# A change to a kernel

A Trainium2 kernel in raw Bass. Each change is traced through the code before it is run; then its result is given, and at the end why.

## The inputs

From the reference program:

~~~python
D_MODEL = 1024
BATCH = 1
SEQ = 512
DEPTH = 2
N_EVEN = (DEPTH + 1) // 2
N_ODD = DEPTH // 2
EPS = 1e-6
ROPE_THETA = 10000.0
BLOCK = 128
A_HEADS = 8
A_KV_HEADS = 2
A_GROUP = A_HEADS // A_KV_HEADS
A_HEAD_DIM = D_MODEL // 16
A_WINDOW = 128
A_WIDTH = A_HEADS * A_HEAD_DIM
A_KV_WIDTH = A_KV_HEADS * A_HEAD_DIM
B_WIDTH = D_MODEL // 2
POOL_WINDOWS = (2, 4, 8, 16)
B_GROUPS = len(POOL_WINDOWS)
B_GROUP_DIM = B_WIDTH // B_GROUPS
EVEN_IN = A_WIDTH + 2 * A_KV_WIDTH + B_WIDTH
C_HEADS = 8
C_NOPE = 64
C_ROPE = 32
C_VDIM = 64
C_Q_RANK = D_MODEL // 4
C_KV_RANK = D_MODEL // 8
C_WIDTH = C_HEADS * C_VDIM
D_WIDTH = D_MODEL // 2
D_BLOCKS = 8
D_BLOCK_DIM = D_WIDTH // D_BLOCKS
CONV_WIDTH = 4
LRU_C = 8.0
ODD_IN = C_Q_RANK + C_KV_RANK + C_ROPE + 2 * D_WIDTH
D_FF = 4 * D_MODEL
F32 = jnp.float32
DEPTH_2 = 1
PLE_DIM = 256
D_MIX = D_MODEL
HEAD_DIM = 64
RMS_EPS = 1e-6
CONV_W = D_MIX // 4
CONV_K = 3
NSA_HEADS = 6
NSA_KV_HEADS = 2
NSA_GROUP = NSA_HEADS // NSA_KV_HEADS
def setup_inputs(seed=0):
    out = dict(first_inputs(seed))
    for name, value in second_inputs(seed + 1).items():
        if name != "x":
            out[name + "_2"] = value
    return out
def setup_inputs(seed=0):
    import zlib
    import numpy as np
    out = dict(_drawn_inputs(seed))
    spreads = {}
    factors = {'e_norm_mix': 4.451,
     'e_sink': 8.0,
     'e_pool_scale': 4.474,
     'o_norm_mix': 3.407,
     'o_g_cq': 8.0,
     'o_g_ckv': 8.0,
     'o_conv_b': 10.306,
     'o_lru_ba': 64.0,
     'o_lru_bx': 64.0,
     'final_norm': 7.958,
     'conv_b_2': 28.294,
     'norm_mlp': 6.632,
     'norm_mix_2': 5.162,
     'cmp_pe_2': 23.27,
     'p_2': 8.0,
     'w_ple_gate_2': 8.0,
     'w_ple_proj_2': 8.0}
    for name, (base, spread) in spreads.items():
        noise = np.random.default_rng([zlib.crc32(name.encode()), seed]).standard_normal(out[name].shape)
        drawn = base * np.exp(spread * noise) if base else spread * noise
        out[name] = __import__('jax').numpy.asarray(drawn.astype(out[name].dtype))
    for name, factor in factors.items():
        out[name] = (out[name] * factor).astype(out[name].dtype)
    return out
~~~

## The kernel

This version passes the check below. Parts that the changes do not touch are left out, as marked.

~~~python
from contextlib import ExitStack
import concourse.bass as bass
import numpy as np
from concourse import mybir
F32 = mybir.dt.float32
F32R = mybir.dt.float32r
ALU = mybir.AluOpType
ACT = mybir.ActivationFunctionType
AX = mybir.AxisListType.X
P = 128
SEQ = 512
D = 1024
KT = D // P
TT = SEQ // P
FF = 4 * D
SUBS = 8
RING = 4
EPS = 1e-6
NEG = -1e30
EVEN_HEADS, EVEN_GROUP = 8, 4
LRU_C = 8.0
MLA_HEADS, NOPE, ROPE = 8, 64, 32
NSA_R, HD = 3, 64
CMP_BLOCK, CMP_STRIDE = 32, 16
# ... lines 25 to 34 stand in the diff
TILE0, SUB0, NTILES = {}, {}, {}
_t = _s = 0
for _name, _n, _k in STAGES:
    TILE0[_name], SUB0[_name], NTILES[_name] = _t, _s, _n
# ... lines 39 to 44 left out
    for name, tiles, k in STAGES:
# ... lines 46 to 72 left out
NORMS = [("even", 8), ("mlp0", 8), ("odd", 8), ("cq", 2), ("ckv", 1), ("mlp1", 8), ("final", 16),
         ("mix2", 0), ("out", 8)]
NORM, SQ0, NORM_TILES = {}, {}, dict(NORMS)
_t = 0
for _i, (_name, _n) in enumerate(NORMS):
    NORM[_name], SQ0[_name] = _i, _t
# ... lines 79 to 86 left out
    at, out = 0, {}
# ... lines 88 to 105 left out
def program(nc, x_t, stream, params, consts, ropes, invcnt, p_t, out_t):
    with ExitStack() as ctx:
        def sb(name, shape, dt=F32):
            return ctx.enter_context(nc.sbuf_tensor(name, shape, dt))
        def sem(name):
            return ctx.enter_context(nc.semaphore(name))
# ... lines 112 to 124 stand in the diff
        con = sb("con", [P, NCONST])
        par = sb("par", [P, NPARAM])
        negm = sb("negm", [P, 96])
        den = sb("den", [P, 96])
        rden = sb("rden", [P, 96])
        gates = sb("gates", [P, TT * 32])
        small = sb("small", [P, 16, 8])
        std = sb("std", [P, len(NORMS), TT])
        rtok = sb("rtok", [P, len(NORMS), TT])
# ... lines 134 to 136 left out
        bank = [ctx.enter_context(nc.psum_tensor(f"bank{i}", [P, SEQ], F32)) for i in range(8)]
        raw_in = [sem(f"raw_in{i}") for i in range(RING)]
        hi_made, lo_made, block_used = sem("hi_made"), sem("lo_made"), sem("block_used")
        acc_full, z_ready = sem("acc_full"), sem("z_ready")
        split_hi, split_lo = sem("split_hi"), sem("split_lo")
        sq_ready, sq_used = sem("sq_ready"), sem("sq_used")
        std_ready, rtok_ready, rms_full, rms_ready = sem("std_ready"), sem("rtok_ready"), sem("rms_full"), sem("rms_ready")
        x_in = [sem(f"x_in{m}") for m in range(KT)]
        par_in, con_in, rope_in, inv_in, p_in = (sem(s) for s in ("par_in", "con_in", "rope_in", "inv_in", "p_in"))
        rot_full, roped = sem("rot_full"), sem("roped")
        turned, v_tok = sem("turned"), sem("v_tok")
        s_full, masked, sink_put, exp_done = sem("s_full"), sem("masked"), sem("sink_put"), sem("exp_done")
        p_ready, pt_full, pt_ready, pv_done = sem("p_ready"), sem("pt_full"), sem("pt_ready"), sem("pv_done")
        o_out = sem("o_out")
# ... lines 151 to 157 stand in the diff
        log_den, lse_ready, lse_full, lse_exp = sem("log_den"), sem("lse_ready"), sem("lse_full"), sem("lse_exp")
        ls_max, ple_sig = sem("ls_max"), sem("ple_sig")
        vstep, y_ready, stored = sem("vstep"), sem("y_ready"), sem("stored")
        def c(name, lo=0, hi=None):
            a, b = CCOL[name]
            return con[:, a + lo:(b if hi is None else a + hi)]
        def g(name, i=0, n=1):
            return par[:, PCOL[name][0] + i:PCOL[name][0] + i + n]
        ident = c("ident")
# ... lines 167 to 170 left out
        z0, z1, z2 = Z(0), Z(1), Z(2)
        splits = {}
        def place(name, op, first, n):
            for i in range(n):
# ... lines 175 to 184 stand in the diff
            return ap.rearrange("p (a r) -> p r a", r=r)
        def residues(ap, r):
            return ap.rearrange("p (r a) -> p r a", r=r)
        def unit(u, family):
            if family == "even":
                lo, hi, b = u["lo"], u["hi"], slice(64 * u["g"], 64 * u["g"] + 64)
                off = P * (lo - u["qt"] + 1)
                return dict(q=z0(u["j"])[b, P * u["qt"]:P * (u["qt"] + 1)], k=z0(4)[b, P * lo:P * hi], n=P * (hi - lo),
                            mask=c("band", off, off + P * (hi - lo)), scale=HD ** -0.5, sink=4 * u["g"] + u["j"],
                            v=[z0(5)[:, P * t + 64 * u["g"]:P * t + 64 * u["g"] + 64] for t in range(lo, hi)],
                            out=(64 * u["g"], P * u["qt"]), gate=None)
# ... lines 196 to 204 stand in the diff
                qt, br = u["qt"], u["branch"]
                n = N_CMP if br == 0 else P * (qt + 1)
                col = 32 * qt + 9 * u["g"] + 3 * u["r"] + br
                return dict(q=z2(8 + u["r"])[b, P * qt:P * (qt + 1)], n=n,
                            k=cmpk[b, 0:N_CMP] if br == 0 else z2(11 + 2 * br)[b, 0:n],
                            mask=c("cmpmask", 32 * qt, 32 * qt + N_CMP) if br == 0 else c("causal", 640 - n, 640),
                            scale=HD ** -0.5, sink=None,
# ... lines 212 to 256 left out
        def _(pe):
            seen = {"split": 0}
            def need_split(name, i):
                n = SPLIT0[name] + i + 1
                if n > seen["split"]:
                    pe.wait_ge(split_lo, n)
                    seen["split"] = n
# ... lines 264 to 283 left out
            def linear(name, operand, n=SEQ, subs=None, after=None, headed=0):
                t0, s, ntiles = TILE0[name], SUB0[name], NTILES[name]
                nsub = {a: k for a, _, k in STAGES}[name]
                count = subs or (lambda i: nsub)
                end = s + sum(count(i) for i in range(ntiles))
                s += SUBS * headed
                for i in range(headed, ntiles):
                    t = t0 + i
                    if t >= 4:
                        pe.wait_ge(z_ready, t - 3)
                    for k in range(count(i)):
                        if s % SUBS == 0:
                            pe.wait_ge(lo_made, s // SUBS + 1)
                        hi, lo = operand(i, k)
                        mm = product(bank[4 + t % 4][:, 0:n], s // SUBS % RING, s % SUBS, hi, lo, k == 0, k == count(i) - 1)
                        s += 1
                        if (s % SUBS == 0 or s == end) and k < count(i) - 1:
                            mm.then_inc(block_used, 1)
                    mm.then_inc(acc_full, 1)
                    if after:
                        after(i)
            def split_operand(name):
                def operand(i, k):
                    need_split(name, k)
                    return splits[name, k]
                return operand
            def norm_sums(name, tiles=None):
                for m in range(NORM_TILES[name]) if tiles is None else tiles:
# ... lines 312 to 318 stand in the diff
                pe.wait_ge(rtok_ready, NORM[name] + 1)
# ... lines 320 to 337 stand in the diff
                    if turn_count[0] >= 2:
                        pe.wait_ge(v_tok, turn_count[0] - 1)
                    for t in range(TT):
# ... lines 341 to 350 stand in the diff
                            pe.wait_ge(masked, gu - 1)
                        pe.matmul(bank[2 + step % 2][:, 0:u["n"]], u["q"], u["k"], start=True, stop=True).then_inc(s_full, 1)
                    i = step - TURN_LAG
                    if 0 <= i < n:
# ... lines 355 to 358 left out
                        for a in range(0, u["n"], P):
                            w = min(P, u["n"] - a)
                            mm = pe.transpose(bank[4 + i % 2][0:w, a:a + P], probs(i, SEQ)[:, a:a + w], ident)
                        mm.then_inc(pt_full, 1)
# ... lines 363 to 380 left out
            def mlp(layer):
# ... lines 382 to 399 left out
                def down(i, j, first, last):
                    pe.wait_ge(lo_made, RING * i + (b1 + j + 1))
                    pe.wait_ge(mlp_lo, RING * i + (layer * FF // P + j + 1))
                    for m in range(KT):
                        if first and m == 4:
                            pe.wait_ge(z_ready, t1)
                        mm = product(bank[m][:, :], (b1 + j) % RING, m, mlp_op[:, 0, j % 2, :], mlp_op[:, 1, j % 2, :], first, last)
                        if last:
                            mm.then_inc(acc_full, 1)
                    if not last:
                        mm.then_inc(block_used, 1)
# ... lines 411 to 414 left out
                        down(i, j, False, False)
                for j in range(RING):
                    down(FF // P // RING - 1, j, False, j == RING - 1)
            pe.wait_ge(con_in, 16)
# ... lines 419 to 425 stand in the diff
            pe.wait_ge(v_tok, 1)
            pe.wait_ge(z_ready, TILE0["eout"])
            attention("even")
            linear("eout", lambda i, k: (need_split("pooled" if k >= 4 else "eattn", k % 4),
                                         splits["pooled" if k >= 4 else "eattn", k % 4])[1],
                   after=behind("mlp0"))
            mlp(0)
            pe.wait_ge(z_ready, TILE0["oin"])
# ... lines 434 to 455 stand in the diff
            mlp(1)
            pe.wait_ge(z_ready, TILE0["zin"])
            head("zin", "mix2", "final")
            norm_spread("final")
            norm_spread("mix2")
            def at_zin(n):
                if n == 8:
                    pe.wait_ge(silu_made, 1)
                    for t in range(TT):
                        mm = pe.transpose(bank[0][:, 32 * t:32 * (t + 1)], z2(17)[0:32, P * t:P * (t + 1)],
                                          ident[0:32, 0:32])
                    mm.then_inc(gates_turned, 1)
# ... lines 468 to 517 left out
        def _(act):
            prepared = [0]
            def prepare(n):
                while prepared[0] <= min(n, NBLOCKS - 1):
                    b = prepared[0]
                    act.wait_ge(raw_in[b % RING], 16 * (b // RING + 1))
                    if b >= RING:
                        what, count = BLOCK_END[b - RING]
                        act.wait_ge(acc_full if what == "tile" else block_used, count)
                    nc.scalar.activation(w_hi[:, b % RING, :], raw[:, b % RING, :], ACT.Copy).then_inc(hi_made, 1)
                    prepared[0] += 1
            def prepare_stage(name):
                i = [s[0] for s in STAGES].index(name)
                end = SUB0[STAGES[i + 1][0]] if i + 1 < len(STAGES) else NBLOCKS * SUBS
                prepare(end // SUBS - 1 + RING - 1)
            def hi_of(name, i, src, scale=1.0):
                nc.scalar.activation(splits[name, i][0], src, ACT.Copy, scale=scale).then_inc(split_hi, 1)
            def square(name, m, src, scale=1.0):
                q = SQ0[name] + m
                if q >= 2:
                    act.wait_ge(sq_used, q - 1)
# ... lines 539 to 545 stand in the diff
                    if stage:
                        prepare(SUB0[stage] // SUBS + m + RING - 1)
                    ready(m)
                    square(name, m, x[:, m, :])
                    if gain:
                        hi_of(name, m, x[:, m, :], g(gain, m))
# ... lines 552 to 561 stand in the diff
                        if u["sink"] is not None:
                            act.wait_ge(sink_put, gu + 1)
                        if step >= 4:
                            act.wait_ge(pt_full, gu - 3)
                        w = u["n"] + (u["sink"] is not None)
                        nc.scalar.activation(probs(step, w), tmp[:, step % 2, 0:w], ACT.Exp,
                                             bias=negm[:, step:step + 1], scale=-1.0,
                                             accum_out=den[:, step:step + 1]).then_inc(exp_done, 1)
                    i = step - TURN_LAG
                    if 0 <= i < n:
                        u, gu = units[i], u0 + i
                        act.wait_ge(pt_full, gu + 1)
                        if i >= 2:
                            act.wait_ge(pv_done, gu - 1)
                        w, m = (u["n"] + P - 1) // P * P, min(P, u["n"])
                        nc.scalar.activation(tmp[0:m, 4 + i % 2, 0:w], bank[4 + i % 2][0:m, 0:w],
                                             ACT.Copy).then_inc(pt_ready, 1)
                    for k in groups_after(family, step):
                        evacuate(k)
# ... lines 581 to 649 left out
            for i in range(4):
                act.wait_ge(z_ready, TILE0["pool"] + i + 1)
                hi_of("pooled", i, z0(10 + i))
            def even_out(k):
                if k == 0:
                    act.wait_ge(acc_full, TILE0["pool"] + 4)
                group_done("even", k)
                hi_of("eattn", k, bank[(GROUP0["even"] + k) % 2][:, :])
            attention("even", even_out)
            act.dma_start(rope[:, :, :], ropes[1]).then_inc(rope_in, 16)
# ... lines 660 to 694 stand in the diff
            prepare_stage("ukn")
            prepare_stage("uv")
# ... lines 697 to 710 stand in the diff
            for m in range(KT):
                act.wait_ge(z_ready, TILE0["down1"] + m + 1)
                square("final", 2 * m, x[:, m, :])
# ... lines 714 to 716 left out
            act.wait_ge(src_ready, 14)
            nc.scalar.activation(std[:, NORM["mix2"], :], small[:, 11, 0:TT], ACT.Sqrt, bias=c("eps"),
                                 scale=1.0 / D).then_inc(std_ready, 1)
# ... lines 720 to 769 left out
        def _(dve):
            steps = [0]
            def mark(ins):
                ins.then_inc(vstep, 1)
                steps[0] += 1
                return steps[0]
            def step(ins):
                dve.wait_ge(vstep, mark(ins))
            TTn, TS, STT = nc.vector.tensor_tensor, nc.vector.tensor_scalar, nc.vector.scalar_tensor_tensor
            def lo_of(name, i, src, scale=None):
                e = SPLIT0[name] + i
                dve.wait_ge(split_hi, e + 1)
                hi, lo = splits[name, i]
                if scale is None:
                    return TTn(lo, src, hi.bitcast(F32), ALU.subtract).then_inc(split_lo, 1)
                return STT(lo, src, scale, hi.bitcast(F32), ALU.mult, ALU.subtract).then_inc(split_lo, 1)
            def spread(name, slot=0, then=None, gain=None):
                k = NORM[name]
                dve.wait_ge(std_ready, k + 1)
                if gain is None:
                    nc.vector.reciprocal(rtok[:, k, :], std[:, k, :]).then_inc(rtok_ready, 1)
                else:
                    step(nc.vector.reciprocal(small[:, 9, 0:TT], std[:, k, :]))
                    TTn(rtok[:, k, :], small[:, 9, 0:TT], gain, ALU.mult).then_inc(rtok_ready, 1)
                if then:
# ... lines 795 to 801 stand in the diff
                    if ready:
                        ready(m)
                    lo_of(name, m, x[:, m, :], g(gain, m))
                spread(name)
            def taken(name, i):
                t = TILE0[name] + i
                dve.wait_ge(acc_full, t + 1)
                return bank[4 + t % 4]
            def scaled(name, i, out, slot=0, m=P):
                src = taken(name, i)
                TTn(out[0:m, :], src[0:m, :], rms[0:m, slot, :], ALU.mult).then_inc(z_ready, 1)
            def residual(name):
# ... lines 814 to 838 stand in the diff
                        inverted = mark(nc.vector.reciprocal(rden[:, i:i + 1], den[:, i:i + 1]))
                    if s < n:
                        u, gu = units[s], u0 + s
                        if s >= 2:
                            dve.wait_ge(exp_done, gu - 1)
                        if u["sink"] is not None:
                            col = small[:, 13, u["sink"]:u["sink"] + 1]
                            nc.vector.tensor_copy(tmp[:, s % 2, u["n"]:u["n"] + 1], col).then_inc(sink_put, 1)
                        dve.wait_ge(s_full, gu + 1)
                        nc.vector.tensor_tensor_reduce(
                            tmp[:, s % 2, 0:u["n"]], bank[2 + s % 2][:, 0:u["n"]], u["mask"], -u["scale"],
                            3e38 if u["sink"] is None else col, ALU.add, ALU.min, negm[:, s:s + 1]).then_inc(masked, 1)
# ... lines 851 to 886 left out
            def cut_conv(out, src, taps, w, bias, done=None):
                at = [i for i, s in enumerate(taps) if s == 0][0]
                step(TS(out, src, w(at), bias, ALU.mult, ALU.add))
                others = [i for i, s in enumerate(taps) if s]
                for i in others:
                    a, b = max(0, -taps[i]), SEQ - max(0, taps[i])
                    ins = STT(out[:, a:b], src[:, a + taps[i]:b + taps[i]], w(i), out[:, a:b], ALU.mult, ALU.add)
                    if done is not None and i == others[-1]:
                        ins.then_inc(done, 1)
                    else:
                        step(ins)
            def log_decay():
# ... lines 899 to 911 left out
                TS(small[:, 14, :], small[:, 9, :], -LRU_C, None, ALU.mult).then_inc(sp_made, 1)
                TS(small[:, 15, :], small[:, 9, :], -LRU_C / 2, None, ALU.mult).then_inc(sp_made, 1)
            dve.wait_ge(par_in, 16)
            TS(small[:, 13, :], g("sink", 0, 8), -1.0, None, ALU.mult)
            norm("even", "g_even", lambda m: dve.wait_ge(x_in[m], 16))
            log_decay()
# ... lines 918 to 924 stand in the diff
            for grp in range(4):
                u = z0(6 + grp)
                dve.wait_ge(z_ready, TILE0["ein"] + 6 + grp + 1)
                if grp:
                    dve.wait_ge(src_ready, grp)
                else:
                    dve.wait_ge(roped, 5)
# ... lines 932 to 946 left out
            for i in range(4):
                src = taken("pool", i)
                TS(z0(10 + i), src[:, :], g("pool_scale", i), None, ALU.mult).then_inc(z_ready, 1)
            for i in range(4):
                lo_of("pooled", i, z0(10 + i))
            def even_out(k):
                src = group_bank("even", k)
                lo_of("eattn", k, src[:, :])
            dve.wait_ge(src_ready, 4)
            attention("even", even_out)
            residual("eout")
# ... lines 958 to 1019 stand in the diff
            mlp(1)
            def second_norm():
                first = rtok[:, NORM["final"], :]
                step(TTn(small[:, 11, 4:8], first, first, ALU.mult))
                TTn(small[:, 11, 0:TT], small[:, 11, 4:8], bank[0][:, TT:2 * TT], ALU.mult).then_inc(src_ready, 1)
# ... lines 1025 to 1028 left out
            def code_positions():
                for i in range(4):
                    kv, half = i // 2, i % 2
# ... lines 1032 to 1137 left out
def sub_blocks(w, cols=None):
    k, _ = w.shape
    if cols is not None:
        wide = np.zeros((k, len(cols)), w.dtype)
        there = np.asarray(cols) >= 0
        wide[:, there] = w[:, np.asarray(cols)[there]]
        w = wide
    m = w.shape[1]
    if m % P:
        w = np.concatenate([w, np.zeros((k, P - m % P), w.dtype)], axis=1)
    return w.reshape(k // P, P, -1, P).transpose(2, 0, 1, 3)
# ... lines 1149 to 1154 left out
def padded(blocks):
    blocks = blocks.reshape(-1, P, P)
    short = -len(blocks) % SUBS
    return np.concatenate([blocks, np.zeros((short, P, P), blocks.dtype)]) if short else blocks
def heads(n_pairs, stride, offset=0, dh=64):
    return [offset + dh * (j + stride * s) + i for j in range(n_pairs) for s in range(2) for i in range(dh)]
def weight_stream(a):
    span = lambda lo, n: list(range(lo, lo + n))
    out = []
    ein = heads(4, 4) + span(512, 768)
    out.append(padded(sub_blocks(a["e_w_in"][0], ein)))
    out.append(padded(a["e_w_pool"][0]))
    rows = heads(4, 4) + span(512, 512)
    out.append(padded(sub_blocks(a["e_w_out"][0][rows])))
    def mlp(layer):
        out.append(padded(sub_blocks(a["w_mlp1"][layer])))
# ... lines 1171 to 1182 stand in the diff
    out.append(padded(sub_blocks(a["o_w_ukv"][0], ukn)))
    uv = [P * h + 64 + i for h in range(MLA_HEADS) for i in range(64)]
    out.append(padded(sub_blocks(a["o_w_ukv"][0], uv)))
    out.append(padded(sub_blocks(a["o_w_out"][0])))
# ... lines 1187 to 1191 left out
    tiles = sub_blocks(a["w_in_2"][0], zin)[ZIN]
# ... lines 1193 to 1199 left out
    gate, proj = sub_blocks(a["w_ple_gate_2"][0]), sub_blocks(a["w_ple_proj_2"][0])
    out.append(padded(np.concatenate([gate, proj], axis=1)))
# ... lines 1202 to 1205 left out
    tiles = lambda v: v.reshape(-1, P).T
    pe = a["cmp_pe_2"][0].transpose(2, 0, 1).reshape(HD, 2 * CMP_BLOCK)
    w2 = pair_diagonal(a["cmp_w2_2"][0])
    bias = np.stack([a["o_lru_ba"][0], a["o_lru_bx"][0]], axis=1)
# ... lines 1210 to 1216 left out
    return np.ascontiguousarray(np.concatenate([parts[n].reshape(P, w) for n, w in PARAM_COLS], axis=1))
# ... lines 1218 to 1226 left out
    rot = np.zeros((2, P, P))
    for first, half, which in ((0, 32, 0), (64, 32, 0), (64, 16, 1)):
# ... lines 1229 to 1237 left out
    return np.concatenate([parts[k].reshape(P, w) for k, w in CONST_COLS], axis=1).astype(np.float32)
# ... lines 1239 to 1241 left out
    for layer, first, half, n in ((0, 0, 32, 4), (1, 64, 16, 2)):
# ... lines 1243 to 1266 left out
~~~

## The check

Each version is built for the chip and then run in the instruction-level simulator with its race detector on. The run must end, and the outputs must be finite and agree with the reference within bounds. A version can fail by a data race, a semaphore race, a deadlock, NaN or inf, wrong values, a read of memory that it has not written, or a refusal by the build. The simulator fills memory that was never written with NaN and refuses most reads of bytes that still belong to an earlier tile.

## Change 1, to the kernel above

~~~diff
--- before.py
+++ after.py
@@ -25,10 +25,12 @@
 N_CMP = (SEQ - CMP_BLOCK) // CMP_STRIDE + 1
 DILATIONS = (1, 4, 16)
 STAGES = [("ein", 10, 8), ("pool", 4, 1), ("eout", 8, 8), ("up0", 32, 8), ("down0", 8, 32),
-          ("oin", 12, 8), ("lru", 16, 1), ("uq", 8, 2), ("ukn", 8, 1), ("uv", 4, 1), ("oout", 8, 8),
+          ("oin", 6, 8), ("lru_a", 8, 1), ("oin_b", 2, 8), ("lru_b", 8, 1), ("oin_c", 4, 8), ("uq", 8, 2), ("ukn", 8, 1), ("uv", 4, 1), ("oout", 8, 8),
           ("up1", 32, 8), ("down1", 8, 32), ("zin", 6, 8),
           *((f"{kind}{i}", n, 8) for i in range(8) for kind, n in (("zin_by", 1), ("cmp", 0))),
           ("zin_rest", 19, 8), ("out2", 8, 8), ("ple", 16, 5)]
+OIN = [4, 5, 6, 7, 8, 9, 10, 11, 0, 1, 2, 3]
+LRU_UNITS = [0, 4, 1, 5, 2, 6, 3, 7]
 ZIN = [11, 12, 13, 14, 16, 17, 27, 28, 29, 15, 2, 4, 3, 5, 0, 1, 6, 7, 18, 19, 20, 30, 31, 32, 8, 9, 10,
        21, 22, 23, 24, 25, 26]
 assert sorted(ZIN) == list(range(33))
@@ -112,13 +114,14 @@
         arena = sb("arena", [P, 49, SEQ])
         base = nc.sbuf_base - 49 * SEQ * 4
         opA = nc.alloc_sbuf_tensor_at("opA", [P, 2, KT, SEQ], F32R, offset=base)
+        op_any = nc.alloc_sbuf_tensor_at("op_any", [P, 49, SEQ], F32R, offset=base)
         opC = nc.alloc_sbuf_tensor_at("opC", [P, 2, KT, SEQ], F32R, offset=base + 33 * SEQ * 4)
         x = sb("x", [P, KT, SEQ])
         raw = sb("raw", [P, RING, D])
         w_hi = sb("w_hi", [P, RING, D], F32R)
         w_lo = sb("w_lo", [P, RING, D], F32R)
         mlp_op = sb("mlp_op", [P, 2, 2, SEQ], F32R)
-        more = nc.alloc_sbuf_tensor_at("more", [P, 2, SEQ], F32, offset=nc.sbuf_base - 4 * SEQ * 4)
+        more = nc.alloc_sbuf_tensor_at("more", [P, 4, SEQ], F32, offset=nc.sbuf_base - 4 * SEQ * 4)
         tmp = sb("tmp", [P, 6, SEQ])
         rms = sb("rms", [P, 3, SEQ])
         rope = sb("rope", [P, 2, SEQ])
@@ -151,7 +154,7 @@
         relu_made, mlp_hi, mlp_lo = sem("relu_made"), sem("mlp_hi"), sem("mlp_lo")
         src_ready = sem("src_ready")
         key_rope = sem("key_rope")
-        gate_sig, decay_made, beta_sq, beta_made, gelu_made = (sem(s) for s in ("gate_sig", "decay_made", "beta_sq", "beta_made", "gelu_made"))
+        decay_made, beta_sq, beta_made, gelu_made = (sem(s) for s in ("decay_made", "beta_sq", "beta_made", "gelu_made"))
         lam_act, sp_made = sem("lam_act"), sem("sp_made")
         silu_made, hid_in, hid_sig, hid_made, cmp_full, cmp_ready = (sem(s) for s in ("silu_made", "hid_in", "hid_sig", "hid_made", "cmp_full", "cmp_ready"))
         gates_turned, gates_ready = sem("gates_turned"), sem("gates_ready")
@@ -175,10 +178,22 @@
                 splits[name, i] = (op[:, 0, first + i, :], op[:, 1, first + i, :])
         for name, op, first, n in (
                 ("even", opC, 0, 8), ("pool", opC, 0, 4), ("pooled", opC, 4, 4), ("eattn", opC, 0, 4),
-                ("mlp0", opA, 0, 8), ("odd", opA, 0, 8), ("xc", opA, 0, 4), ("cq", opA, 4, 2), ("ckv", opA, 6, 1),
-                ("lru", opA, 4, 4), ("mattn", opA, 0, 4), ("mlp1", opC, 0, 8), ("mix2", opC, 0, 8),
+                ("mlp0", opA, 0, 8), ("odd", opA, 0, 8), ("ckv", opA, 6, 1), ("mlp1", opC, 0, 8), ("mix2", opC, 0, 8),
                 ("conv2", opC, 0, 2), ("nsa", opC, 2, 3), ("dil", opC, 5, 3), ("ple", opA, 0, 8)):
             place(name, op, first, n)
+        for i in range(4):
+            splits["xc", i] = splits["cq", i % 2] = (mlp_op[:, 0, i % 2, :], mlp_op[:, 1, i % 2, :])
+            splits["lru", i] = (op_any[:, 16 + 4 + i, :], op_any[:, 16 + 8 + i, :])
+            splits["mattn", i] = (op_any[:, (4, 5, 12, 13)[i], :], op_any[:, 16 + (0, 1, 14, 15)[i], :])
+        mla_q = [arena[:, i, :] for i in (0, 1, 2, 3, 8, 9, 10, 11)]
+        mla_k = [z1(i) for i in (12, 13, 16, 17, 20, 21, 24, 25)]
+        mla_v = [z1(28), z1(29), arena[:, 7, :], arena[:, 15, :]]
+        def decay_tmp(u):
+            return z1(4 + u) if u < 4 else tmp[:, u - 4, :]
+        def gate(kind, u):
+            return 8 * (u // 4) + 4 * kind + u % 4
+        def gate_tile(kind, u):
+            return z1(12 + gate(kind, u))
         opE = nc.alloc_sbuf_tensor_at("opE", [P, 2, 4, SEQ], F32R, offset=base + 18 * SEQ * 4)
         place("cmp", opE, 0, 4)
         def dilate(ap, r):
@@ -196,9 +211,9 @@
             if family == "mla":
                 h, qt = u["h"], u["qt"]
                 at = 64 * (h % 2)
-                return dict(q=z1(12 + h)[0:96, P * qt:P * (qt + 1)], k=z1(20 + h)[0:96, :], n=SEQ,
+                return dict(q=mla_q[h][0:96, P * qt:P * (qt + 1)], k=mla_k[h][0:96, :], n=SEQ,
                             mask=c("causal", 0, SEQ), scale=(NOPE + ROPE) ** -0.5, sink=None,
-                            v=[z1(28 + h // 2)[:, P * t + at:P * t + at + 64] for t in range(TT)],
+                            v=[mla_v[h // 2][:, P * t + at:P * t + at + 64] for t in range(TT)],
                             out=(at, P * qt), gate=None)
             b = slice(64 * u["g"], 64 * u["g"] + 64)
             if "r" in u:
@@ -312,7 +327,7 @@
                     pe.wait_ge(sq_ready, SQ0[name] + m + 1)
                     for t in range(TT):
                         col = t + (TT * (m % 2) if name == "final" else 0)
-                        mm = pe.matmul(bank[0][:, col:col + 1], tmp[:, 4 + (SQ0[name] + m) % 2, P * t:P * (t + 1)], c("ones"),
+                        mm = pe.matmul(bank[2 if name == "ckv" else 0][:, col:col + 1], tmp[:, 4 + (SQ0[name] + m) % 2, P * t:P * (t + 1)], c("ones"),
                                        start=(m == 0 and t == 0), stop=(m == NORM_TILES[name] - 1), skip_group_check=True)
                     mm.then_inc(sq_used, 1)
             def norm_spread(name):
@@ -320,18 +335,17 @@
                 if name == "mix2":
                     pe.wait_ge(rms_ready, NORM[name])
                 for t in range(TT):
-                    mm = pe.matmul(bank[1][:, P * t:P * (t + 1)], rtok[:, NORM[name], t:t + 1].broadcast_to([P, P]), ident,
+                    mm = pe.matmul(bank[3 if name == "ckv" else 1][:, P * t:P * (t + 1)], rtok[:, NORM[name], t:t + 1].broadcast_to([P, P]), ident,
                                    start=True, stop=True)
                 mm.then_inc(rms_full, 1)
             def behind(name):
                 return lambda i: norm_sums(name, [i - 2]) if i >= 2 else None
             turn_count = [0]
-            def rotate(first, tiles, rot, m):
-                for i, (tile, ready) in enumerate(tiles):
-                    pe.wait_ge(z_ready, ready)
-                    if i >= 2:
-                        pe.wait_ge(roped, first + i - 1)
-                    pe.matmul(bank[2 + i % 2][0:m, :], rot[0:m, 0:m], tile[0:m, :], start=True, stop=True).then_inc(rot_full, 1)
+            def rotate(n, tile, ready, rot, m, b):
+                pe.wait_ge(z_ready, ready)
+                if n >= 2:
+                    pe.wait_ge(roped, n - 1)
+                pe.matmul(bank[b][0:m, :], rot[0:m, 0:m], tile[0:m, :], start=True, stop=True).then_inc(rot_full, 1)
             def turn_values(tiles):
                 for tile, ready in tiles:
                     pe.wait_ge(z_ready, ready)
@@ -341,10 +355,11 @@
                         mm = pe.transpose(bank[turn_count[0] % 2][:, P * t:P * (t + 1)], tile[:, P * t:P * (t + 1)], ident)
                     mm.then_inc(turned, 1)
                     turn_count[0] += 1
-            def attention(family):
+            def attention(family, beside=lambda step: None):
                 units, u0 = FAMILY[family], UNIT0[family]
                 n = len(units)
                 for step in range(n + VALUE_LAG):
+                    beside(step)
                     if step < n:
                         u, gu = units[step], u0 + step
                         if step >= 2:
@@ -419,7 +434,8 @@
             head("ein", "even", "even")
             norm_spread("even")
             linear("ein", split_operand("even"), headed=HEAD)
-            rotate(0, [(z0(i), TILE0["ein"] + i + 1) for i in range(5)], c("rot_even"), P)
+            for i in range(5):
+                rotate(i, z0(i), TILE0["ein"] + i + 1, c("rot_even"), P, 2 + i % 2)
             turn_values([(z0(5), TILE0["ein"] + 6)])
             linear("pool", lambda i, k: (need_split("pool", i), splits["pool", i])[1])
             pe.wait_ge(roped, 5)
@@ -434,22 +450,33 @@
             head("oin", "odd", "odd")
             norm_spread("odd")
             linear("oin", split_operand("odd"), headed=HEAD)
-            linear("lru", lambda i, k: (need_split("xc", i % 4), splits["xc", i % 4])[1])
-            norm_sums("cq")
-            norm_spread("cq")
+            for part, at in (("a", 0), ("b", 2)):
+                linear(f"lru_{part}", lambda i, k: (need_split("xc", at + i // 4), splits["xc", at + i // 4])[1])
+                if part == "a":
+                    linear("oin_b", split_operand("odd"))
+            linear("oin_c", split_operand("odd"), after=lambda i: norm_sums("cq", [i - 2]) if i >= 2 else None)
             norm_sums("ckv")
-            norm_spread("ckv")
-            linear("uq", split_operand("cq"))
+            def spread_ranks(i):
+                if i == 2:
+                    norm_spread("cq")
+                    norm_spread("ckv")
+                    rotate(5, z1(3), TILE0["oin_c"] + 4, c("rot_mla"), 96, 2)
+            linear("uq", split_operand("cq"), after=spread_ranks)
+            for h in range(2):
+                rotate(6 + h, mla_q[h], TILE0["uq"] + h + 1, c("rot_mla"), 96, 3 - h)
             linear("ukn", split_operand("ckv"))
             linear("uv", split_operand("ckv"))
-            rotate(5, [(z1(3), TILE0["oin"] + 4)] + [(z1(12 + h), TILE0["uq"] + h + 1) for h in range(MLA_HEADS)],
-                   c("rot_mla"), 96)
-            turn_values([(z1(28 + i), TILE0["uv"] + i + 1) for i in range(4)])
-            pe.wait_ge(roped, 14)
-            pe.wait_ge(key_rope, MLA_HEADS)
+            turn_values([(mla_v[i], TILE0["uv"] + i + 1) for i in range(4)])
             pe.wait_ge(v_tok, 5)
             pe.wait_ge(z_ready, TILE0["oout"])
-            attention("mla")
+            def beside_mla(step):
+                h = step // 4 + 2
+                if step % 4 == 1 and h < MLA_HEADS:
+                    rotate(6 + h, mla_q[h], TILE0["uq"] + h + 1, c("rot_mla"), 96, 6 + h % 2)
+                if step % 4 == 0 and step // 4 < MLA_HEADS:
+                    pe.wait_ge(roped, 7 + step // 4)
+                    pe.wait_ge(key_rope, step // 4 + 1)
+            attention("mla", beside_mla)
             linear("oout", lambda i, k: (need_split("lru" if k >= 4 else "mattn", k % 4),
                                          splits["lru" if k >= 4 else "mattn", k % 4])[1],
                    after=behind("mlp1"))
@@ -539,7 +566,7 @@
                 nc.scalar.activation(tmp[:, 4 + q % 2, :], src, ACT.Square, scale=scale).then_inc(sq_ready, 1)
             def root(name, n):
                 act.wait_ge(sq_used, SQ0[name] + NORM_TILES[name])
-                nc.scalar.activation(std[:, NORM[name], :], bank[0][:, 0:TT], ACT.Sqrt, bias=c("eps"),
+                nc.scalar.activation(std[:, NORM[name], :], bank[2 if name == "ckv" else 0][:, 0:TT], ACT.Sqrt, bias=c("eps"),
                                      scale=1.0 / n).then_inc(std_ready, 1)
             def norm(name, gain, ready, stage=None):
                 for m in range(KT):
@@ -552,10 +579,11 @@
                 root(name, D)
             def rows(stage):
                 return lambda m: act.wait_ge(z_ready, TILE0[stage] + m + 1)
-            def attention(family, evacuate):
+            def attention(family, evacuate, beside=lambda step: None):
                 units, u0 = FAMILY[family], UNIT0[family]
                 n = len(units)
                 for step in range(n + VALUE_LAG + 1):
+                    beside(step)
                     if step < n:
                         u, gu = units[step], u0 + step
                         act.wait_ge(masked, gu + 1)
@@ -660,35 +688,62 @@
             norm("mlp0", "g_mlp0", rows("eout"), "eout")
             mlp(0)
             norm("odd", "g_odd", rows("down0"))
-            prepare_stage("oin")
-            for i in range(4):
-                act.wait_ge(src_ready, 4 + i + 1)
-                act.wait_ge(acc_full, TILE0["oin"] + 12)
-                hi_of("xc", i, z1(28 + i))
-            prepare_stage("lru")
-            for i in range(16):
-                act.wait_ge(z_ready, TILE0["lru"] + i + 1)
-                nc.scalar.activation(z1(12 + i), z1(12 + i), ACT.Sigmoid).then_inc(gate_sig, 1)
+            b = SUB0["oin"] // SUBS
+            half = len(LRU_UNITS) // 2
+            def xc_hi(part):
+                for i in (2 * part, 2 * part + 1):
+                    act.wait_ge(src_ready, 4 + i + 1)
+                    if part:
+                        act.wait_ge(acc_full, TILE0["oin_b"])
+                    hi_of("xc", i, z1(28 + i))
+            def gates_of(part):
+                t0 = TILE0["lru_b" if part else "lru_a"]
+                act.wait_ge(z_ready, t0)
+                for i in range(2 * half):
+                    act.wait_ge(acc_full, t0 + i + 1)
+                    u, kind = LRU_UNITS[half * part + i // 2], i % 2
+                    nc.scalar.activation(gate_tile(kind, u), bank[4 + (t0 + i) % 4][:, :], ACT.Sigmoid,
+                                         bias=g("gate_b", gate(kind, u))).then_inc(z_ready, 1)
+            def decays_of(part):
+                for i in range(half):
+                    u = LRU_UNITS[half * part + i]
+                    act.wait_ge(z_ready, TILE0["lru_b" if part else "lru_a"] + 2 * half)
+                    nc.scalar.activation(decay_tmp(u), gate_tile(0, u), ACT.Exp,
+                                         scale=small[:, 14, u:u + 1]).then_inc(decay_made, 1)
+                    nc.scalar.activation(gate_tile(0, u), gate_tile(0, u), ACT.Tanh,
+                                         scale=small[:, 15, u:u + 1]).then_inc(decay_made, 1)
+                    if i == 1:
+                        prepare(b + (14 if part else 11))
+            def betas_of(part):
+                for i in range(half * part, half * (part + 1)):
+                    act.wait_ge(beta_sq, i + 1)
+                    u = LRU_UNITS[i]
+                    nc.scalar.activation(decay_tmp(u), decay_tmp(u), ACT.Sqrt, scale=-1.0).then_inc(beta_made, 1)
             act.wait_ge(sp_made, 2)
-            def decay_tmp(u):
-                return z1(4 + u) if u < 4 else tmp[:, u - 4, :]
-            def gate_tile(kind, u):
-                return z1(12 + 8 * (u // 4) + 4 * kind + u % 4)
-            for u in range(8):
-                act.wait_ge(gate_sig, 8 * (u // 4) + u % 4 + 1)
-                nc.scalar.activation(decay_tmp(u), gate_tile(0, u), ACT.Exp, scale=small[:, 14, u:u + 1]).then_inc(decay_made, 1)
-                nc.scalar.activation(gate_tile(0, u), gate_tile(0, u), ACT.Tanh, scale=small[:, 15, u:u + 1]).then_inc(decay_made, 1)
-            for u in range(8):
-                act.wait_ge(beta_sq, u + 1)
-                nc.scalar.activation(decay_tmp(u), decay_tmp(u), ACT.Sqrt, scale=-1.0).then_inc(beta_made, 1)
+            prepare(b + 6)
+            xc_hi(0)
+            prepare(b + 9)
+            gates_of(0)
+            prepare(b + 10)
+            xc_hi(1)
+            decays_of(0)
+            prepare(b + 12)
+            gates_of(1)
+            prepare(b + 13)
+            betas_of(0)
             for j in range(4):
                 nc.scalar.activation(z1(8 + j), z1(8 + j), ACT.Gelu_apprx_tanh).then_inc(gelu_made, 1)
-            act.wait_ge(src_ready, 12)
+            decays_of(1)
+            betas_of(1)
             for m in range(2):
+                act.wait_ge(z_ready, TILE0["oin_c"] + m + 1)
                 square("cq", m, z1(m))
                 hi_of("cq", m, z1(m), g("g_cq", m))
+                prepare(b + 15 + m)
             root("cq", 2 * P)
+            act.wait_ge(z_ready, TILE0["oin_c"] + 3)
             square("ckv", 0, z1(2))
+            act.wait_ge(acc_full, TILE0["oin_c"] + 4)
             hi_of("ckv", 0, z1(2), g("g_ckv"))
             root("ckv", P)
             prepare_stage("uq")
@@ -697,14 +752,16 @@
             act.wait_ge(roped, 6)
             for h in range(MLA_HEADS):
                 act.wait_ge(z_ready, TILE0["ukn"] + h + 1)
-                nc.scalar.activation(z1(20 + h)[64:96, :], z1(3)[64:96, :], ACT.Copy).then_inc(key_rope, 1)
-            for i in range(4):
-                act.wait_ge(acc_full, TILE0["uv"] + 4)
-                hi_of("lru", i, z1(8 + i))
+                nc.scalar.activation(mla_k[h][64:96, :], z1(3)[64:96, :], ACT.Copy).then_inc(key_rope, 1)
+            def beside_mla(step):
+                if step in (2, 4, 6, 8):
+                    i = step // 2 - 1
+                    act.wait_ge(src_ready, 8 + i + 1)
+                    hi_of("lru", i, z1(8 + i))
             def mla_out(k):
                 group_done("mla", k)
                 hi_of("mattn", k, bank[(GROUP0["mla"] + k) % 2][:, :])
-            attention("mla", mla_out)
+            attention("mla", mla_out, beside_mla)
             norm("mlp1", "g_mlp1", rows("oout"), "oout")
             mlp(1)
             act.wait_ge(src_ready, 13)
@@ -795,7 +852,7 @@
                     dve.wait_ge(rtok_ready, k + 1)
                     then()
                 dve.wait_ge(rms_full, k + 1)
-                nc.vector.tensor_copy(rms[:, slot, :], bank[1][:, :]).then_inc(rms_ready, 1)
+                nc.vector.tensor_copy(rms[:, slot, :], bank[3 if name == "ckv" else 1][:, :]).then_inc(rms_ready, 1)
                 dve.wait_ge(rms_ready, k + 1)
             def norm(name, gain, ready=None):
                 for m in range(KT):
@@ -814,25 +871,25 @@
                 for m in range(KT):
                     src = taken(name, m)
                     TTn(x[:, m, :], src[:, :], x[:, m, :], ALU.add).then_inc(z_ready, 1)
-            def rotate(first, tiles, m):
-                for i, tile in enumerate(tiles):
-                    dve.wait_ge(rot_full, first + i + 1)
-                    if i >= 2:
-                        dve.wait_ge(roped, first + i - 1)
-                    a, b = tmp[0:m, 2 * (i % 2), :], tmp[0:m, 2 * (i % 2) + 1, :]
-                    mark(TTn(a, tile[0:m, :], rope[0:m, 0, :], ALU.mult))
-                    step(TTn(b, bank[2 + i % 2][0:m, :], rope[0:m, 1, :], ALU.mult))
-                    TTn(tile[0:m, :], a, b, ALU.add).then_inc(roped, 1)
+            def rotate(n, tile, m, b, scratch):
+                dve.wait_ge(rot_full, n + 1)
+                if n:
+                    dve.wait_ge(roped, n)
+                one, two = (t[0:m, :] for t in scratch)
+                mark(TTn(one, tile[0:m, :], rope[0:m, 0, :], ALU.mult))
+                step(TTn(two, bank[b][0:m, :], rope[0:m, 1, :], ALU.mult))
+                TTn(tile[0:m, :], one, two, ALU.add).then_inc(roped, 1)
             values = [0]
             def turn_values(tiles):
                 for tile in tiles:
                     values[0] += 1
                     dve.wait_ge(turned, values[0])
                     nc.vector.tensor_copy(tile, bank[(values[0] - 1) % 2][:, :]).then_inc(v_tok, 1)
-            def attention(family, evacuate):
+            def attention(family, evacuate, beside=lambda step: None):
                 units, u0 = FAMILY[family], UNIT0[family]
                 n = len(units)
                 for s in range(n + VALUE_LAG + 1):
+                    beside(s)
                     i = s - NORM_LAG
                     if 0 <= i < n:
                         dve.wait_ge(exp_done, u0 + i + 1)
@@ -918,7 +975,8 @@
             for i in range(10):
                 scaled("ein", i, z0(i))
             dve.wait_ge(rope_in, 16)
-            rotate(0, [z0(i) for i in range(5)], P)
+            for i in range(5):
+                rotate(i, z0(i), P, 2 + i % 2, (tmp[:, 2 * (i % 2), :], tmp[:, 2 * (i % 2) + 1, :]))
             turn_values([z0(5)])
             dve.wait_ge(inv_in, 16)
             wide = [tmp[:, 2 * i:2 * i + 2, :].rearrange("p a b -> p (a b)") for i in range(2)]
@@ -958,62 +1016,92 @@
             norm("mlp0", "g_mlp0")
             mlp(0)
             norm("odd", "g_odd")
-            for i in range(12):
-                scaled("oin", i, z1(i))
-            for j in range(4):
-                dve.wait_ge(z_ready, TILE0["oin"] + 4 + j + 1)
-                cut_conv(z1(28 + j), z1(4 + j), (-2, -1, 0, 1), lambda i, j=j: g("conv_w", 4 * i + j), g("conv_b", j),
+            def conv(j):
+                dve.wait_ge(z_ready, TILE0["oin"] + j + 1)
+                cut_conv(z1(28 + j), z1(4 + j), (-2, -1, 0, 1), lambda i: g("conv_w", 4 * i + j), g("conv_b", j),
                          src_ready)
-            for j in range(4):
-                lo_of("xc", j, z1(28 + j))
-            for i in range(16):
-                src = taken("lru", i)
-                TS(z1(12 + i), src[:, :], g("gate_b", i), None, ALU.add).then_inc(z_ready, 1)
-            def decay_tmp(u):
-                return z1(4 + u) if u < 4 else tmp[:, u - 4, :]
-            def gate_tile(kind, u):
-                return z1(12 + 8 * (u // 4) + 4 * kind + u % 4)
-            for u in range(8):
-                dve.wait_ge(decay_made, 2 * u + 2)
+            def lru_decay(pos):
+                u = LRU_UNITS[pos]
+                dve.wait_ge(decay_made, 2 * pos + 2)
                 e, r = decay_tmp(u), gate_tile(0, u)
                 step(STT(e, e, 1.0, r, ALU.add, ALU.mult))
                 step(TS(r, e, 1.0, None, ALU.add))
                 STT(e, r, 1.0, e, ALU.add, ALU.mult).then_inc(beta_sq, 1)
-            for u in range(8):
-                dve.wait_ge(gate_sig, 8 * (u // 4) + 4 + u % 4 + 1)
+            def lru_scan(pos):
+                u = LRU_UNITS[pos]
                 ig = gate_tile(1, u)
                 step(TTn(ig, ig, z1(28 + u % 4), ALU.mult))
-                dve.wait_ge(beta_made, u + 1)
+                dve.wait_ge(beta_made, pos + 1)
                 step(TTn(ig, ig, decay_tmp(u), ALU.mult))
                 back = slice(None, None, -1) if u >= 4 else slice(None)
                 ins = nc.vector.tensor_tensor_scan(decay_tmp(u)[:, back], gate_tile(0, u)[:, back], ig[:, back], 0.0,
                                                    ALU.mult, ALU.add)
                 step(ins)
-                if u >= 4:
-                    j = u - 4
-                    step(TTn(decay_tmp(j), decay_tmp(j), decay_tmp(u), ALU.add))
-                    dve.wait_ge(gelu_made, j + 1)
-                    TTn(z1(8 + j), z1(8 + j), decay_tmp(j), ALU.mult).then_inc(src_ready, 1)
+            def lru_out(j):
+                step(TTn(decay_tmp(j), decay_tmp(j), decay_tmp(4 + j), ALU.add))
+                dve.wait_ge(gelu_made, j + 1)
+                TTn(z1(8 + j), z1(8 + j), decay_tmp(j), ALU.mult).then_inc(src_ready, 1)
+            for j in range(2):
+                scaled("oin", j, z1(OIN[j]))
+                conv(j)
+            scaled("oin", 2, z1(OIN[2]))
+            for j in range(2):
+                lo_of("xc", j, z1(28 + j))
+            scaled("oin", 3, z1(OIN[3]))
+            conv(2)
+            scaled("oin", 4, z1(OIN[4]))
+            conv(3)
+            scaled("oin", 5, z1(OIN[5]))
+            for j in range(2, 4):
+                lo_of("xc", j, z1(28 + j))
+            dve.wait_ge(z_ready, TILE0["oin_b"])
+            for i in range(2):
+                scaled("oin_b", i, z1(OIN[6 + i]))
+                lru_decay(2 * i)
+                lru_decay(2 * i + 1)
+            dve.wait_ge(z_ready, TILE0["oin_c"])
+            for i in range(2):
+                lru_scan(2 * i)
+                lru_scan(2 * i + 1)
+                scaled("oin_c", i, z1(OIN[8 + i]))
+                lru_out(i)
+            lru_decay(4)
+            lru_decay(5)
+            scaled("oin_c", 2, z1(OIN[10]))
+            lru_decay(6)
+            lru_decay(7)
             for m in range(2):
                 lo_of("cq", m, z1(m), g("g_cq", m))
+            scaled("oin_c", 3, z1(OIN[11]))
             spread("cq", 1)
             lo_of("ckv", 0, z1(2), g("g_ckv"))
             spread("ckv", 2)
+            dve.wait_ge(rope_in, 32)
+            dve.wait_ge(z_ready, TILE0["oin_c"] + 4)
+            rotate(5, z1(3), 96, 2, (tmp[:, 0, :], tmp[:, 1, :]))
             for h in range(MLA_HEADS):
-                scaled("uq", h, z1(12 + h), 1, 96)
+                scaled("uq", h, mla_q[h], 1, 96)
+                if h in (1, 3):
+                    lru_scan(h + 3)
+                    lru_scan(h + 4)
+                    lru_out(h // 2 + 2)
+            for h in range(2):
+                rotate(6 + h, mla_q[h], 96, 3 - h, (more[:, 2, :], more[:, 3, :]))
             for h in range(MLA_HEADS):
-                scaled("ukn", h, z1(20 + h), 2, 64)
+                scaled("ukn", h, mla_k[h], 2, 64)
             for i in range(4):
-                scaled("uv", i, z1(28 + i), 2)
-            dve.wait_ge(rope_in, 32)
-            rotate(5, [z1(3)] + [z1(12 + h) for h in range(MLA_HEADS)], 96)
-            turn_values([z1(28 + i) for i in range(4)])
-            for i in range(4):
-                lo_of("lru", i, z1(8 + i))
+                scaled("uv", i, mla_v[i], 2)
+            turn_values(mla_v)
+            def beside_mla(step):
+                h = (step - 2) // 4 + 2
+                if step % 4 == 2 and h < MLA_HEADS:
+                    rotate(6 + h, mla_q[h], 96, 6 + h % 2, (more[:, 2, :], more[:, 3, :]))
+                if step in (2, 4, 6, 8):
+                    lo_of("lru", step // 2 - 1, z1(8 + step // 2 - 1))
             def mla_out(k):
                 src = group_bank("mla", k)
                 lo_of("mattn", k, src[:, :])
-            attention("mla", mla_out)
+            attention("mla", mla_out, beside_mla)
             residual("oout")
             TTn(small[:, 12, :], g("g_final", 0, 8), g("g_mix2", 0, 8), ALU.mult).then_inc(src_ready, 1)
             norm("mlp1", "g_mlp1")
@@ -1171,12 +1259,13 @@
         out.append(padded(sub_blocks(a["w_mlp2"][layer]).transpose(1, 0, 2, 3)))
     mlp(0)
     oin = span(0, 384) + [-1] * 64 + span(384, 32) + [-1] * 32 + span(416, 1024)
-    out.append(padded(sub_blocks(a["o_w_in"][0], oin)))
+    oin = sub_blocks(a["o_w_in"][0], oin)[OIN]
     gates = np.stack([a["o_lru_wa"][0], a["o_lru_wx"][0]], axis=1)
     lru = np.zeros((2, 2, 4, P, P), gates.dtype)
     lru[:, :, :, :64, :64] = gates[:, :, 0::2]
     lru[:, :, :, 64:, 64:] = gates[:, :, 1::2]
-    out.append(padded(lru))
+    lru = np.stack([lru[u // 4, kind, u % 4] for u in LRU_UNITS for kind in range(2)])
+    out += [padded(part) for part in (oin[:6], lru[:8], oin[6:8], lru[8:], oin[8:])]
     uq = [96 * h + i if i < 96 else -1 for h in range(MLA_HEADS) for i in range(P)]
     out.append(padded(sub_blocks(a["o_w_uq"][0], uq)))
     ukn = [P * h + i if i < 64 else -1 for h in range(MLA_HEADS) for i in range(P)]
~~~

### Trace

1. Hunks in order.
- STAGES: `oin`/`lru` become oin 6, lru_a 8, oin_b 2, lru_b 8, oin_c 4 tiles; `OIN` and `LRU_UNITS` added.
- `op_any` aliases the arena as F32R; `more` grows from 2 to 4 tiles, over `mlp_op`.
- `gate_sig` goes.
- Splits: xc/cq move to `mlp_op`, lru/mattn to arena tiles; new `mla_q`, `mla_k`, `mla_v`.
- PE: ckv sums and spread use banks 2/3; single-tile `rotate`; interleaved linears; `beside` hooks with banks 6/7.
- ACT: sigmoid straight from PSUM with `z_ready` increments, staged `prepare`, `beside_mla`.
- DVE: `conv`, `lru_decay`, `lru_scan`, `lru_out` interleaved; scratch `more[:, 2:4]`.
- Host: the stream is permuted to match.

2. Stream size and order. Old: 96 + 16 sub-blocks. New: 48+8+16+8+32 = 112. With b the first oin block: oin b..b+5, lru_a b+6, oin_b b+7..8, lru_b b+9, oin_c b+10..13, uq b+14..15, ukn b+16, uv b+17. The host emits `oin[:6], lru[:8], oin[6:8], lru[8:], oin[8:]`, the same order. lru tiles follow u = 0,4,1,5 with both kinds, so tiles 0..3 need x-tile 0 and 4..7 need x-tile 1. PE uses `at + i // 4`: equal. The bias index `gate(kind,u)` = 8(u//4)+4kind+u%4 is the old tile number. Values match.

3. Does `z_ready`, now incremented by two engines, race? DVE ends oin at TILE0["lru_a"]; ACT starts with `act.wait_ge(z_ready, t0)`. DVE then has `dve.wait_ge(z_ready, TILE0["oin_b"])` before oin_b. ACT's second batch waits for TILE0["lru_b"], and DVE waits for TILE0["oin_c"]. Each handover is a full count, so only one engine increments in any interval.

4. xc double use of `mlp_op`. xc 2 overwrites slot 0 while lru_a may read it. `if part: act.wait_ge(acc_full, TILE0["oin_b"])` needs all eight lru_a tiles finished. DVE's lo waits on `split_hi` after that. cq then replaces xc 2/3: ACT has already waited for the last lru_b `acc_full` in `gates_of(1)`. Ordered.

5. Could the staged `prepare` calls deadlock? A block needs the end of the block four before.
- `prepare(b+6)` needs oin tile 2, and its block is already prepared.
- `prepare(b+9)` needs oin tile 5, whose PE wait is for tiles 0 and 1 evacuated; DVE does those before `lo_of("xc",0)`.
- `prepare(b+11)` in `decays_of(0)` needs oin_b tile 0; its weights b+7 are ready.
- `prepare(b+14)` needs oin_c tile 0, b+10 being ready.
- `prepare(b+16)` needs oin_c tile 2. PE increments `acc_full` before `after(2)` asks for square cq 0, which ACT has already issued.

`betas_of(1)` needs `lru_decay(4..7)`; DVE reaches them after `scaled("oin_c",2)`, whose matmul precedes the `sq_ready` wait. No cycle.

6. LRU hazards. Position 0 is unit 0: `decay_made` >= 2. Position 7 is unit 7: >= 16, equal to ACT's total. `beta_made` pos+1 follows the same `LRU_UNITS` order. ACT Exp reads its own Sigmoid output, but waits for `z_ready` t0+8 first, so the same-engine read is covered. Exp overwrites z1(4), z1(5) after src_ready 6, and z1(6), z1(7) after src_ready 8, hence after the convs. Gelu reads z1(10), z1(11), covered by the lru_b wait. `lru_out(j)` follows scans of j and 4+j for j = 0,1,2,3. What DVE chains directly inside `lru_decay`, `lru_scan` and `lru_out` uses `step`.

7. Rank norms. The cq sums stay in bank 0, ckv in bank 2. `root("cq")` therefore cannot collide with ckv sums. `hi_of("ckv")` overwrites arena 6, part of the odd operand, after `act.wait_ge(acc_full, TILE0["oin_c"] + 4)`. PE runs uq tiles 0..2 before the spreads; tile 2 needs `z_ready` oin_c+3, available before DVE blocks on `rms_full`. The ckv spread waits for rtok 5, which follows ACT's read of bank 2. Thus rotate 5 may overwrite bank 2. Rotate 6 takes bank 3; its wait for uq tile 0 follows DVE's copy of bank 3. Rotate 7 takes bank 2 after `roped` >= 6.

8. DVE rotate 5 uses tmp 0/1, last held by units 4 and 5; `lru_out(0)` and `lru_out(1)` came earlier. Units 6 and 7 in tmp 2/3 remain intact until the uq loop: scans 4,5 at h=1 and 6,7 at h=3. Rotates 6 onward write `more[:, 2]` and `more[:, 3]`, the lo halves of cq. DVE has taken every uq `acc_full` by then. Successive scratch reuse is held by `dve.wait_ge(roped, n)`.

9. New arena placement, taking z1(i) as arena 16+i (consistent with `op_any[:, 16 + 8 + i]` for the in-place lo of z1(8+i)). mla_q takes 0..3 and 8..11, free of ckv's 6 and 14. mla_v's 7 and 15 are also free. mla_k takes gate tiles after all scans on DVE. mattn hi 4,5,12,13 and lo z1 0,1,14,15 overlap no q, k or v. lru hi z1(4+i) is the decay tile, written after src_ready 9+i; lo in z1(8+i) waits for its hi. An elementwise in-place subtract is harmless.

10. Attention hooks. Before step 0 PE needs `roped` 7 and `key_rope` 1. Bank 2's reader, rotate 7, finished before the `z_ready` of uv. PE step 1 issues rotate 8 into bank 6; DVE takes it at step 2; PE needs `roped` 9 at step 8. Middle: rotate 10 at PE step 9 reuses bank 6 with `roped` >= 9, which means rotate 8 done. Last: rotate 13 at step 21, DVE step 22, `roped` 14 needed at step 28. ACT hi of lru at steps 2,4,6,8 and DVE's lo at the same steps wait only on earlier steps. The four-steps-per-head unit order is in left-out lines, as is the exact location of the probability buffers. Old `more` had two tiles and ACT reuses four probability slots, which fits slots outside tiles 2 and 3.

11. Are split counts still in order? The visible order of hi writes is xc, cq, ckv, lru, mattn, as before. Group 0 of mla can end only after step 7 plus the value lag, and lru 3 is issued at the start of step 8. SPLIT0's own lines are left out.

12. Operands: `op_any` is F32R like opA, hi goes through `.bitcast(F32)` as elsewhere, Sigmoid reads PSUM on ACT and writes fp32 SBUF. As the Trainium skill's ScalarE page says, bias may be a per-partition [128,1] operand. Legal.

13. Weighing. No fault follows from the printed lines. The riskiest access is the rewrite of the `mlp_op` slots for xc 2/3, closed by `act.wait_ge(acc_full, TILE0["oin_b"])`; next comes the shared `z_ready`, closed by the full-count handovers. The remaining doubt is unit order and hidden buffers. The forecast is that the version will pass.

Verdict before the run: it passes the check (chance of passing: 80 in 100).

### Result

The version passed the check.

## Why change 1 passed

A near version failed with a data race:

~~~text
RaceCondition: Single-core race (core 0)
WRITE(more_52) without proper synchronization with prior op READ(mlp_op) which is PE instruction #2666, but this WRITE is only synchronized with PE instructions through #2664.
Prior Instruction I-2146 :  PE Matmult out=[dt.float32@bank5_set:[[512, 128], [1, 512]]] in=[dt.float32r@mlp_op_set+1024:[[2048, 128], [1, 512]], dt.float32r@w_hi_set+1792:[[4096, 128], [1, 128]]] start_tensor_calc=False stop_tensor_calc=False tile_size=(128, 128) tile_position=(0, 0) 
[cut]
~~~

From that version to this one:

~~~diff
--- before.py
+++ after.py
@@ -1079,5 +1079,5 @@
             dve.wait_ge(rope_in, 32)
             dve.wait_ge(z_ready, TILE0["oin_c"] + 4)
-            rotate(5, z1(3), 96, 2, (more[:, 2, :], more[:, 3, :]))
+            rotate(5, z1(3), 96, 2, (tmp[:, 0, :], tmp[:, 1, :]))
             for h in range(MLA_HEADS):
                 scaled("uq", h, mla_q[h], 1, 96)
~~~

The fragile place is the scratch of `rotate(5, ...)` on DVE. `more` covers the same four tiles as `mlp_op`, so `more[:, 2, :]` and `more[:, 3, :]` are the lo halves of slots 0 and 1. The change puts cq there, as the operand of uq.

PE issues rotation 5 inside `spread_ranks` at `i == 2`, with uq tiles 3 to 7 still ahead. DVE's `dve.wait_ge(rot_full, n + 1)` therefore covers PE only up to that rotation.

The near version used `more` as scratch there. Its message names a PE read of `mlp_op_set+1024`, which is tile 2 (lo, slot 0), into `bank5`. uq starts at tile 90 and block 97. Tile 93 falls in bank 5, and `w_hi_set+1792` is ring slot 1, sub-block 6. The read is thus uq tile 3, k = 0, which comes after rotation 5. The write was synchronized only through #2664, short of #2666.

The passing line takes `(tmp[:, 0, :], tmp[:, 1, :])`. These hold units 4 and 5, last read in `lru_out(0)` and `lru_out(1)`, whose add is a `step`. Rotations 6 onward may use `more`, because DVE has by then waited for every uq `acc_full` in `scaled("uq", ...)`. The deciding rule, an order through a semaphore between engines sharing bytes, comes from the message and the code.

On a chip. No chip run of this version is shown, and a pass in the simulator leaves that open.

The trace in hindsight. The forecast was right. Step 8 decided it: rotation 5 writes `tmp`, whose units are finished, and rotations 6 onward write the cq lo halves only after all uq `acc_full` waits. It did not spell out that PE still has uq tiles 3 to 7 to run at rotation 5.

Step 5 is false in "`betas_of(1)` needs `lru_decay(4..7)`; DVE reaches them after `scaled("oin_c",2)`": `lru_decay(4)` and `lru_decay(5)` precede that call; only 6 and 7 follow it. Step 10 is also inexact in "wait only on earlier steps": DVE's `lo_of("lru", ...)` waits through `split_hi` for the hi that ACT issues at the start of the same step. That hi waits for nothing later, so no cycle follows.

Steps 10 and 11 leaned on left-out lines for unit order, probability buffers, the value lag and SPLIT0. The pass settles those doubts for the simulator.

To carry over. When a change parks a matmul operand in a buffer that another name aliases as scratch, list the matmuls issued after the one whose semaphore the scratch writer waits for, and check that none still reads those bytes.
